# A change to a kernel

A Trainium2 kernel in raw Bass. Each change is traced through the code before it is run; then its result is given, and at the end why.

## The inputs

From the reference program:

~~~python
D_MODEL = 1024
BATCH = 1
SEQ = 256
DEPTH = 1
D_MIX = D_MODEL
D_CONV = D_MIX // 2
D_RET = D_MIX - D_CONV
N_RET_HEADS = 4
RET_HEAD_DIM = D_RET // N_RET_HEADS
CONV_WIDTH = 31
CHUNK = 128
D_FF = ((8 * D_MODEL // 3 + 255) // 256) * 256
D_PLE = 256
ROPE_BASE = 10000.0
EPS = 1e-6
D_IN = 2 * D_CONV + 4 * D_RET
DEPTH_2 = 2
GRID_W = 64
CTX_LEN = 256
N_MIXERS = 2
HEAD_DIM = 64
DA_HEADS = D_MODEL // (2 * HEAD_DIM)
NA_HEADS = D_MODEL // HEAD_DIM
NA_WIN_ROWS = 8
NA_WIN_COLS = 16
D_FF_2 = ((8 * D_MODEL + 3 * 256 - 1) // (3 * 256)) * 256
ROPE_THETA = 10000.0
Q_BLOCK = 128
_drawn_inputs = setup_inputs
def setup_inputs(seed=0):
    out = dict(first_inputs(seed))
    for name, value in second_inputs(seed + 1).items():
        if name != "x":
            out[name + "_2"] = value
    return out
def setup_inputs(seed=0):
    import zlib
    import numpy as np
    out = dict(_drawn_inputs(seed))
    spreads = {}
    factors = {'mix_pre_norm': 4.377,
     'conv_dw_b': 4.599,
     'conv_ln_w': 8.0,
     'conv_ln_b': 8.0,
     'mix_post_norm': 7.416,
     'ffn_pre_norm': 7.502,
     'ffn_post_norm': 8.0,
     'ple_post_norm': 8.0,
     'ada_b_2': 4.408,
     'norm_mix_2': 8.0,
     'norm_ffn_2': 5.067,
     'da_lambda_q1_2': 7.526,
     'da_lambda_k1_2': 8.0,
     'da_subln_2': 8.0,
     'na_rpb_2': 200.0,
     'norm_final_2': 23.274}
    for name, (base, spread) in spreads.items():
        noise = np.random.default_rng([zlib.crc32(name.encode()), seed]).standard_normal(out[name].shape)
        drawn = base * np.exp(spread * noise) if base else spread * noise
        out[name] = __import__('jax').numpy.asarray(drawn.astype(out[name].dtype))
    for name, factor in factors.items():
        out[name] = (out[name] * factor).astype(out[name].dtype)
    return out
~~~

## The kernel

This version passes the check below. Parts that the changes do not touch are left out, as marked.

~~~python
from contextlib import ExitStack
import numpy as np
import concourse.bass as bass
from concourse import mybir
F32 = mybir.dt.float32
F32R = mybir.dt.float32r
BF16 = mybir.dt.bfloat16
ALU = mybir.AluOpType
ACT = mybir.ActivationFunctionType
AX_X = mybir.AxisListType.X
P = 128
D = 1024
KT = D // P
SEQ = 256
NT = 2 * SEQ
# ... lines 16 to 18 left out
HALF = 4
SLOTS = 4
# ... lines 21 to 27 left out
PHASES = [("in_u", 4), ("in_f", 6), ("in_v", 2), ("out", 4), ("pp", 1), ("gu", 22), ("dn", 12), ("pg", 4)]
for _l in range(2):
    PHASES += [(f"q{_l}", 4), (f"k{_l}", 4), (f"v{_l}", 4), (f"wo{_l}", 4), (f"gu{_l}", 22), (f"dn{_l}", 12)]
class Phase:
    def __init__(self, name, step0, steps, pair0):
        self.name, self.step0, self.steps, self.pair0 = name, step0, steps, pair0
        self.per_pair = 3 if name.startswith("dn") else 1
        self.body = 1 if name == "pp" else 2 * self.per_pair
        self.iters = steps // self.body
        self.pairs = 0 if name == "pp" else steps // self.per_pair
def plan():
    out, step, pair = {}, 0, 0
    for name, steps in PHASES:
        out[name] = ph = Phase(name, step, steps, pair)
        step += steps
        pair += ph.pairs
# ... lines 44 to 46 left out
PP0 = 2 * PH["pp"].step0
PP_ROW = 2 * PH["pg"].step0 - 2
PP_BANKS = (0, 1, 0, 7)
RET_BANKS = (0, 1, 0, 1)
Q0, QP0 = 2 * PH["q0"].step0, PH["q0"].pair0
V1 = 2 * PH["v1"].step0
CHUNKS, CHUNK = 4, 6
WOVEN = CHUNK * (CHUNKS - 1)
ATT0 = 3 * DA_H
def chunk_unit(n):
    j, m, half = n // CHUNK, n % CHUNK // 2, n % 2
    return Q0 + 8 * m + 2 * j + half
# ... lines 59 to 63 left out
SUMMED = {"post1": "out", "fpost1": "dn", "ple1": "pg", "f0": "wo0", "m1": "dn0", "f1": "wo1", "final": "dn1"}
# ... lines 65 to 69 left out
_at = 0
for _n, _w in PCOLS:
    PAT[_n] = (_at, _w)
    _at += _w
NPAR = _at
ADA_UNITS = 6 * D // P
ADA_SLOTS = 4
GU_LOOP = 7
# ... lines 78 to 83 stand in the diff
    ADA_WOVEN[_n] = (_per, _slots, _at, _per * PH[_n].pairs)
    _at += _per * PH[_n].pairs
ADA_EARLY = ADA_WOVEN["gu0"][2]
assert _at == 2 * ADA_UNITS and ADA_EARLY == 5 * KT
def ada_row(a):
    return a + (0 if a < 2 * KT or a >= 5 * KT else KT if a < 4 * KT else -2 * KT)
def section(l, part):
    return KT * ([0, 1, 4, 2, 3, 5][part] if l == 0 else part)
# ... lines 92 to 104 left out
def build(nc, wall, wada, cond, xin, pin, par, tab, tab_ret, tab_rope, tab_mask, rpb, out):
    with ExitStack() as ctx:
        sems = {}
        def S(name):
            if name not in sems:
                sems[name] = ctx.enter_context(nc.semaphore(name))
            return sems[name]
# ... lines 112 to 117 left out
        def at(name, shape, offset, dt=F32):
            size = 4 * int(np.prod(shape[1:]))
            assert offset + size <= base + arena_bytes, (name, offset + size - base - arena_bytes)
            return nc.alloc_sbuf_tensor_at(name, shape, dt, offset=offset)
        def sb(name, shape, dt=F32):
            o = cursor[0]
            cursor[0] = (o + 4 * int(np.prod(shape[1:])) + 31) // 32 * 32
            return at(name, shape, o, dt)
        class Region:
            def __init__(self, offset, size):
                self.o, self.end = offset, offset + size
            def take(self, name, shape, dt=F32):
                o = self.o
                self.o = (o + 4 * int(np.prod(shape[1:])) + 31) // 32 * 32
                assert self.o <= self.end, (name, self.o - self.end)
# ... lines 133 to 140 stand in the diff
        wh = sb("wh", [P, SLOTS, HALF, 256], F32R)
        wl = sb("wl", [P, SLOTS, HALF, 256], F32R)
        rstd_at = cursor[0]
        rstd = sb("rstd", [P, SEQ])
        rcol = sb("rcol", [P, NT // P])
        ones = sb("ones", [P, P])
        ident = sb("ident", [P, P])
        mod = sb("mod", [P, 2, 48, 2])
        gsc = sb("gsc", [P, 2, 2, KT, 2])
        lam4 = sb("lam4", [P, 8])
        eps = sb("eps", [P, 1])
        idle = sb("idle", [P, 1])
        big_at = cursor[0]
        BIG = 4 * FT * NT * 2
        assert big_at + BIG <= base + arena_bytes, big_at + BIG - base - arena_bytes
        prm_at = (big_at + BIG + 31) // 32 * 32
        prm = at("prm", [P, NPAR], prm_at)
        sq = at("sq", [P, KT, NT], xs_at)
        yc = at("yc", [P, KT, SEQ], big_at)
# ... lines 160 to 165 stand in the diff
        u = r.take("u", [P, 16, SEQ])
        vb = r.take("vb", [P, 2, 512])
        up = r.take("up", [P, CONV_T, CONV_W - 1 + SEQ])
        cy = r.take("cy", [P, CONV_T, SEQ])
        sw = r.take("sw", [P, 8, SEQ])
        st = r.take("st", [P, RET_H, 384])
        on = r.take("on", [P, 2, RET_H, P])
        dt_ = r.take("dt_", [P, RET_H, 384])
        rcs = r.take("rcs", [P, 2, SEQ])
        ssq = r.take("ssq", [P, 8])
        csb = at("csb", [P, 2, D], big_at + BIG - 8 * D)
        ada = at("ada", [P, ADA_SLOTS, D], big_at + BIG - 8 * D - 4 * D * ADA_SLOTS)
        ada_late = at("ada_late", [P, 2, D], y_at + 8 * D)
# ... lines 179 to 181 left out
        mix = at("mix", [P, KT, SEQ], y_at)
# ... lines 183 to 194 left out
        qkl = at("qkl", [P, 2, 2, NT], qkl_at, F32R)
# ... lines 196 to 202 left out
        swh = at("sww", [P, KT, 2, SEQ], y_at)
# ... lines 204 to 210 left out
        sm1 = at("sm1", [P, 4, 8], rstd_at)
        qks = r.take("qks", [P, 2, SEQ + NT], F32R)
        qksl = r.take("qksl", [P, 2, SEQ + NT], F32R)
        o1 = at("o1", [P, 2, D], y_at)
        e1 = at("e1", [P, 2, 2, 512], y_at + 8 * D)
        mask = at("mask", [P, SEQ], y_at + 12 * D)
        ps = ctx.enter_context(nc.psum_tensor("ps", [P, 8, 512], F32))
# ... lines 218 to 222 left out
        bank_free = S("bank_free")
        def sums(name):
            return rstd_ps if name == "c0" else sums_ps
        def pair_banks(j, n, wide=False):
            if n == SEQ and wide:
                return ps[:, 2 * j:2 * j + 2, 0:SEQ]
            if n == SEQ:
                return ps[:, j, :].rearrange("p (a b) -> p a b", a=2)
            return ps[:, 2 * j:2 * j + 2, :]
        def tile_bank(j, o, n, wide=False):
            return ps[:, j, o * SEQ:o * SEQ + SEQ] if n == SEQ and not wide else ps[:, 2 * j + o, 0:n]
# ... lines 234 to 248 left out
        def run(eng, ph, body, peel=0):
# ... lines 250 to 256 left out
        def pair_done(eng, ph, i, pair):
            late = 1 if ph.name == "out" and pair == 0 else 0
            eng.wait_ge(units_done, i * (2 * ph.body) + (2 * ph.step0 + 2 * ph.per_pair * (pair + 1) + late + SLOTS))
# ... lines 260 to 296 left out
        def _(sp):
            def load(u_, slot, at_=None):
                sp.wait_ge(lo_ready, u_ + 1)
                sp.dma_start(raw[:, slot, :, :], wall[u_ if at_ is None else at_, :, :, :]).then_inc(landed[slot], 16)
# ... lines 301 to 308 left out
            def swap_halves(j):
                sp.wait_ge(bank_free, QP0 + 3 * j + 2 + 2)
# ... lines 311 to 327 left out
            def stream(u0, u1, name=None):
# ... lines 329 to 337 left out
                def body(i, moved):
# ... lines 339 to 441 left out
        def _(pool):
# ... lines 443 to 467 left out
            def rotate(head):
                hh, hd = head % 2, head
                pool.wait_ge(bank_free, QP0 + 3 * (head // 2) + 2 + 2)
# ... lines 471 to 484 left out
                nc.gpsimd.tensor_tensor(qkr[:, hh, :, 0:SEQ], qkr[:, hh, :, 0:SEQ], sww[:, :, hd, :], ALU.add)\
# ... lines 486 to 502 left out
            pool.wait_ge(bank_free, PH["v1"].pair0 + 2)
# ... lines 504 to 516 left out
        @block.scalar
        def _(act):
            def high(u_, n, slot):
                act.wait_ge(landed[slot], n * 16)
                act.wait_ge(units_done, u_ + 1)
                nc.scalar.activation(wh[:, slot, :, :], raw[:, slot, :, :], ACT.Copy).then_inc(hi_ready, 1)
            def high_step(ph, i, j):
                for half in range(2):
                    c = 2 * (ph.step0 + j + 1) + half
# ... lines 526 to 531 stand in the diff
                    high(u_, u_ // SLOTS + 1, u_ % SLOTS)
            def stream_only(ph, peel=0):
                def body(i):
                    for j in range(ph.body):
                        high_step(ph, i, j)
                run(act, ph, body, peel)
            preloads = [0]
            def preload(func):
                if preloads[0]:
# ... lines 541 to 547 left out
            def square_pair(ph, name, n, p, src=None):
# ... lines 549 to 552 left out
                if src is None:
                    pair_done(act, ph, 0, p)
                    src = pair_banks(p % 2, n)
                elif n == NT and p == 3:
                    for o in range(2):
                        if o == 0:
                            act.wait_ge(S("tile_ready"), 1 + (name == "m1"))
                        else:
                            act.wait_ge(bank_free, ph.pair0 + p + 3)
                        nc.scalar.activation(new[:, o, :], src[:, 2 * p + o, 0:n], ACT.Square).then_inc(S("sq_new"), 1)
                    return
                else:
                    act.wait_ge(bank_free, ph.pair0 + p + 3)
                    src = src[:, 2 * p:2 * p + 2, 0:n]
                nc.scalar.activation(new, src, ACT.Square).then_inc(S("sq_new"), 2)
# ... lines 568 to 574 stand in the diff
                root(name, n)
            def norm(name, src, n, h_count=None, t0=0):
                preload(ACT.Sqrt)
                for k in range(KT):
                    if name == "fpre1" and k == 6:
                        high(PP0 + 3, (PP0 + 3) // SLOTS + 1, (PP0 + 3) % SLOTS)
                    if h_count is not None:
                        act.wait_ge(S("h_ready"), h_count + k + 1)
                    nc.scalar.activation(sq[:, k, t0:n], src[:, k, t0:n], ACT.Square).then_inc(S("sq_ready"), 1)
                root(name, n, t0)
            def split(sem, count0, src, n, scale=None, between=None):
                for k in range(KT):
# ... lines 587 to 589 left out
                    nc.scalar.activation(xh[:, k, 0:n], src[:, k, 0:n], ACT.Copy,
                                         scale=1.0 if scale is None else scale[:, k:k + 1]).then_inc(S("xh_ready"), 1)
            def split_shifted(count0, l, shift, n):
                for k in range(KT):
                    act.wait_ge(S("xr_ready"), count0 + k + 1)
                    for c in range(n // SEQ):
                        t = slice(c * SEQ, c * SEQ + SEQ)
                        nc.scalar.activation(xh[:, k, t], y[:, k, t], ACT.Identity,
                                             bias=mod[:, l, section(l, shift) + k, c:c + 1]).then_inc(S("xh_ready"), 1)
            def split_part(count0, l, c, tiles, src):
                for k in tiles:
                    act.wait_ge(S("xr_ready"), count0 + k + 1)
                    nc.scalar.activation(xh[:, k, c * SEQ:c * SEQ + SEQ], src[:, k, :], ACT.Identity,
# ... lines 603 to 609 left out
            high(0, 1, 0)
            root("pre1", SEQ)
            high(1, 1, 1)
            act.wait_ge(S("prm_in"), 16)
            split("xr_ready", 0, y, SEQ, par_ap("mix_pre"))
            def condition_to(banks, parts=(0, 1)):
                for c in parts:
                    nc.scalar.activation(banks[c], csb[:, c, :].rearrange("p (a b) -> p a b", a=2), ACT.Copy)\
                        .then_inc(S("cond_psum"), 1)
            def take(ph, i, j, dst, src, func):
                pair_done(act, ph, i, j)
                act.wait_ge(bank_free, i * 2 + (ph.pair0 + j + 2))
                settled(act)
                nc.scalar.activation(dst, src, func).then_inc(bank_free, 1)
            for i in range(2):
                high_step(PH["in_u"], i, 0)
                if i == 0:
                    preload(ACT.Sigmoid)
                take(PH["in_u"], i, 0, u[:, 2 * i:2 * i + 2, :], pair_banks(0, SEQ), ACT.Sigmoid)
                high_step(PH["in_u"], i, 1)
            act.wait_ge(S("lam_dot"), 1)
            nc.scalar.activation(lam4[:, 2:4], lam4[:, 0:2], ACT.Exp).then_inc(S("lam_exp"), 1)
            def take_qkg(i):
                gate = isinstance(i, int)
                if gate:
                    act.wait_ge(bank_free, PH["in_f"].pair0 + 4 + 2)
# ... lines 636 to 648 left out
            nc.scalar.activation(csb[:], csb[:], ACT.Silu).then_inc(S("cond_ready"), 1)
            act.wait_ge(S("ret_in"), 32)
            nc.scalar.activation(rope_ps, rcs[:], ACT.Copy).then_inc(S("ret_table"), 1)
            for j in range(2):
                high_step(PH["in_v"], 0, j)
                take(PH["in_v"], 0, j, vb[:, :, 256 * j:256 * j + 256],
                     ps[:, 2 * j:2 * j + 1, :].rearrange("p a (b c) -> p (a b) c", b=2), ACT.Copy)
# ... lines 656 to 669 left out
            preload(ACT.Silu)
            for c in range(CONV_T, KT):
                act.wait_ge(S("mix_ret"), c // 2 - 1)
                nc.scalar.activation(xh[:, c, 0:SEQ], mix[:, c, :], ACT.Copy).then_inc(S("xh_ready"), 1)
            act.wait_ge(S("ln_scaled"), 1)
            for c in range(CONV_T):
                nc.scalar.activation(mix[:, c, :], cy[:, c, :], ACT.Silu, scale=par_ap("ln_w", c, 1),
                                     bias=par_ap("ln_b", c, 1)).then_inc(S("mix_conv"), 1)
                act.wait_ge(S("mix_conv"), c + 1)
                nc.scalar.activation(xh[:, c, 0:SEQ], mix[:, c, :], ACT.Copy).then_inc(S("xh_ready"), 1)
            act.dma_start(ptf[:], pin).then_inc(S("p_in"), 16)
            high_step(PH["out"], 0, 1)
# ... lines 682 to 686 left out
            nc.scalar.activation(pth[:], ptf[:], ACT.Copy).then_inc(S("p_hi"), 1)
            square_pair(PH["out"], "post1", SEQ, 1)
            high_step(PH["out"], 0, 2)
            preload(ACT.Sqrt)
            square_pair(PH["out"], "post1", SEQ, 2)
            high_step(PH["out"], 0, 3)
            high(PP0 + 2, (PP0 + 2) // SLOTS + 1, (PP0 + 2) % SLOTS)
# ... lines 694 to 696 left out
            def take_pp(pair):
                if pair < 3:
                    act.wait_ge(S("pp_ready"), pair + 1)
                else:
                    act.wait_ge(units_done, PP0 + 2 + SLOTS)
                nc.scalar.activation(ppo[:, 2 * pair:2 * pair + 2, :],
                                     ps[:, PP_BANKS[pair], :].rearrange("p (a b) -> p a b", a=2), ACT.Copy).then_inc(S("pp_taken"), 1)
            take_pp(0)
            norm("fpre1", h, SEQ, 0)
            split("xr_ready", KT, y, SEQ, None, {2: take_pp, 4: take_pp})
            second_step(PH["gu"])
            take_pp(3)
# ... lines 709 to 722 stand in the diff
                    preload(ACT.Silu)
                body(0, 1)
                with act.Fori(1, ph.iters) as i:
                    body(i)
            gate_up(PH["gu"], SEQ, 0)
            stream_summed(PH["dn"], "fpost1", SEQ)
            second_step(PH["pg"])
            split("h_ready", KT, h, SEQ)
            ph = PH["pg"]
            preload(ACT.Sigmoid)
            for p in range(4):
# ... lines 734 to 736 left out
                nc.scalar.activation(pair_banks(p % 2, SEQ), pair_banks(p % 2, SEQ), ACT.Sigmoid).then_inc(S("sigm_ready"), 1)
                if p < 3:
                    high_step(ph, 0, p + 1)
# ... lines 740 to 745 left out
            for l in range(2):
# ... lines 747 to 749 left out
                if l == 0:
                    preload(ACT.Exp)
                    for u_ in range(Q0 + 2, Q0 + CHUNK + 2):
                        high(u_, u_ // SLOTS + 1, u_ % SLOTS)
                else:
                    high_step(PH["q1"], 0, 0)
                    for k in range(KT):
                        split_part(6 * KT, 1, 1, (k,), y[:, :, SEQ:NT])
                        if k in (2, 3):
                            u_ = 2 * PH["q1"].step0 + 2 + k
                            high(u_, u_ // SLOTS + 1, u_ % SLOTS)
                    for j in range(2, PH["q1"].steps):
                        high_step(PH["q1"], 0, j)
# ... lines 763 to 830 left out
                else:
                    def nprobs(v):
                        for m in range(2):
                            act.wait_ge(S("npt_psum"), v * 2 + (m + 5))
                            act.wait_ge(S("npv_done"), v + 2)
                            nc.scalar.activation(pt1[:, m, :, :], ps[:, 4 + m, :].rearrange("p (a b) -> p a b", a=4), ACT.Copy)\
                                .then_inc(S("npt_ready"), 1)
                    def out_high(b):
                        for t in range(2):
                            act.wait_ge(S("no_t"), 2 * b + t + 1)
                            nc.scalar.activation(xh[:, 4 * b:4 * b + 4, t * P:t * P + P].rearrange("p a (r c) -> p a r c", c=64),
                                                 ps[:, t + 2 * b, :].rearrange("p (a r c) -> p a r c", a=4, c=64)[:, :, :, ::-1],
                                                 ACT.Copy).then_inc(S("oh_ready"), 1)
# ... lines 844 to 860 left out
                if l == 0:
                    for half in range(2):
                        condition_to(csb_late, (half,))
                        if half:
                            preload(ACT.Silu)
                        u_ = 2 * (PH["gu0"].step0 + 1) + half
                        high(u_, u_ // SLOTS + 1, u_ % SLOTS)
                gate_up(PH[f"gu{l}"], n, FT * (l + 1))
                stream_summed(PH[f"dn{l}"], ("m1", "final")[l], n, h)
        @block.tensor
        def _(pe):
            def unit_ready(ph, i, j, half):
                c = 2 * (ph.step0 + j) + half
                pe.wait_ge(lo_ready, i * (2 * ph.body) + (c + 1 + SLOTS))
                return c % SLOTS
            def banks_ready(ph, i, pair):
                pe.wait_ge(bank_free, i * 2 + (ph.pair0 + pair + 1))
            def three(o, wa, wb, xa, xb, start, stop):
# ... lines 879 to 884 stand in the diff
                        pair = j // ph.per_pair
                        if j % ph.per_pair == 0:
                            banks_ready(ph, i, pair)
                        for half in range(2):
                            slot = unit_ready(ph, i, j, half)
                            k0 = 2 * HALF * (j % ph.per_pair) + HALF * half
                            for o in range(2):
                                c = slice(o * P, o * P + P)
                                if within and isinstance(i, int) and (i, j) == (0, 0) and (half, o) in within:
                                    within[half, o]()
                                for kk in range(min(HALF, ktiles - k0)):
                                    k = k0 + kk
# ... lines 897 to 902 stand in the diff
                if first:
                    body(1)
                else:
                    run(pe, ph, body, ph.iters - 1 if within else 0)
            def tokens(ph, tiles, within):
                def body(i):
                    for j in range(2):
                        if j:
                            within()
                        banks_ready(ph, i, j)
                        for half in range(2):
                            slot = unit_ready(ph, i, j, half)
                            for t in range(tiles):
                                o = ps[:, 2 * j + t // 2, (t % 2) * 256:(t % 2) * 256 + 256]
                                for kk in range(HALF):
                                    k = HALF * half + kk
                                    xa, xb = xh[:, k, t * P:t * P + P], xl[:, k, t * P:t * P + P]
                                    s0, s1_ = k == 0 and t % 2 == 0, k == KT - 1
                                    nc.tensor.matmul(o, xa, wh[:, slot, kk, :], start=s0, stop=False, skip_group_check=True)
                                    nc.tensor.matmul(o, xb, wh[:, slot, kk, :], start=False, stop=False, skip_group_check=True)
                                    mm = nc.tensor.matmul(o, xa, wl[:, slot, kk, :], start=False, stop=s1_,
                                                          skip_group_check=True)
                            mm.then_inc(units_done, 1)
                run(pe, ph, body)
            def wide_tokens(ph, within):
                for n in range(8):
                    u_, block, quarter = V1 + n, n // 4, n % 4
                    pe.wait_ge(lo_ready, u_ + 1 + SLOTS)
                    for t in range(4):
                        if n == 0 and t % 2 == 0:
                            pe.wait_ge(bank_free, ph.pair0 + 1 + t // 2)
                        o = ps[:, 4 * block + t, :]
                        for kk in range(2):
                            k = 2 * quarter + kk
                            xa, xb = xh[:, k, t * P:t * P + P], xl[:, k, t * P:t * P + P]
                            wa, wb = wh[:, u_ % SLOTS, kk::2, :], wl[:, u_ % SLOTS, kk::2, :]
                            nc.tensor.matmul(o, xa, wa, start=k == 0, stop=False, skip_group_check=True)
                            nc.tensor.matmul(o, xb, wa, start=False, stop=False, skip_group_check=True)
                            mm = nc.tensor.matmul(o, xa, wb, start=False, stop=k == KT - 1, skip_group_check=True)
# ... lines 942 to 944 left out
            def keep_busy(count, bank):
                for _ in range(count):
                    nc.tensor.matmul(ps[:, bank, 0:SEQ], filler[:, 0:P], filler, start=True, stop=True, skip_group_check=True)
            filler = ones[:].bitcast(BF16)
            def norm_sum(name, n, t0=0, waiting=(0, 0, 0)):
# ... lines 950 to 953 left out
                def column(part, first, last):
                    for t in tokens_:
                        mm = nc.tensor.matmul(sums(name)[:, t:t + 1], part[:, t * P:t * P + P], ones[:, 0:1],
                                              start=first and t == tokens_[0], stop=last, skip_group_check=True)
# ... lines 958 to 963 left out
                elif name in SUMMED:
# ... lines 965 to 967 left out
                    pe.wait_ge(bank_free, PH[SUMMED[name]].pair0 + 5)
# ... lines 969 to 1006 left out
            pe.wait_ge(bank_free, PH["out"].pair0 + 1)
# ... lines 1008 to 1017 left out
            pe.wait_ge(bank_free, PH["out"].pair0 + 2)
# ... lines 1019 to 1049 left out
            def first_pairs():
                ph = PH["out"]
                for n, (half, j) in enumerate(((1, 0), (1, 1), (0, 0), (0, 1))):
                    if half:
                        banks_ready(ph, 0, j)
                    slot = unit_ready(ph, 0, n // 2, n % 2)
                    for o in range(2):
                        c = slice(o * P, o * P + P)
                        for kk in range(HALF):
                            k = HALF * half + kk
                            if o == 0 and j == 0:
                                pe.wait_ge(S("xl_ready"), KT + HALF * (1 - half) + kk + 1)
# ... lines 1062 to 1095 left out
            for l in range(2):
# ... lines 1097 to 1102 left out
                if l == 0:
                    def project(n, part):
                        pair, m, half = n // 2, n % CHUNK // 2, n % 2
                        slot, b = (Q0 + n) % SLOTS, 2 * (pair % 2)
                        if part == 0:
                            if half == 0:
                                pe.wait_ge(bank_free, QP0 + pair + 1)
# ... lines 1110 to 1118 left out
                        else:
                            for t in range(2 * part, 2 * part + 2):
                                o = ps[:, b + part, (t % 2) * 256:(t % 2) * 256 + 256]
                                for kk in range(HALF):
                                    k = HALF * half + kk
                                    xa, xb = xh[:, k, t * P:t * P + P], xl[:, k, t * P:t * P + P]
                                    nc.tensor.matmul(o, xa, wh[:, slot, kk, :], start=k == 0 and t % 2 == 0, stop=False,
                                                     skip_group_check=True)
                                    nc.tensor.matmul(o, xb, wh[:, slot, kk, :], start=False, stop=False, skip_group_check=True)
                                    mm = nc.tensor.matmul(o, xa, wl[:, slot, kk, :], start=False, stop=k == KT - 1,
                                                          skip_group_check=True)
                        if part == 1:
                            mm.then_inc(units_done, 1)
                    def reuse(w, sem, each):
                        if w == WOVEN + 1:
                            pe.wait_ge(bank_free, PH["wo0"].pair0 + 2)
# ... lines 1135 to 1157 left out
                    def values(w):
                        q, head, k3, b = w % 2, w // 3, w % 3, 7 - 4 * set_of(w)
                        reuse(w, "o_taken", 1)
                        pe.wait_ge(bank_free, QP0 + 3 * (head // 2) + 3 + 2)
# ... lines 1162 to 1201 left out
                else:
# ... lines 1203 to 1229 left out
                    def first_scores():
                        pe.wait_ge(bank_free, PH["v1"].pair0 + 4)
# ... lines 1232 to 1239 left out
                    def step(i, w):
# ... lines 1241 to 1247 left out
                        if first and w == 2:
                            pe.wait_ge(bank_free, PH["wo1"].pair0 + 2)
# ... lines 1250 to 1265 left out
        def _(dve):
# ... lines 1267 to 1292 left out
            def modulate(l, w, n):
# ... lines 1294 to 1299 left out
                def low(k):
                    for c, t in enumerate(parts):
                        xh_count[0] += 1
                        dve.wait_ge(S("xh_ready"), xh_count[0])
                        V.scalar_tensor_tensor(xl[:, k, t], y[:, k, t], mod[:, l, section(l, 3 * w) + k, c:c + 1],
                                               xh[:, k, t].bitcast(F32), ALU.add, ALU.subtract).then_inc(S("xl_ready"), 1)
                lagged(scaled, low, 2)
            def modulate_part(l, c, tiles, lows, to):
                t = slice(c * SEQ, c * SEQ + SEQ)
                tiles, lows = list(tiles), list(lows)
                for n_ in range(max(len(tiles), len(lows))):
# ... lines 1311 to 1313 left out
                    for k in lows[n_:n_ + 1]:
# ... lines 1315 to 1318 left out
                        V.scalar_tensor_tensor(xl[:, k, t], to[:, k, :], mod[:, l, section(l, 0) + k, c:c + 1],
                                               xh[:, k, t].bitcast(F32), ALU.add, ALU.subtract).then_inc(S("xl_ready"), 1)
# ... lines 1321 to 1341 left out
            def modulation(l, parts, gains):
# ... lines 1343 to 1350 left out
                for w, name in enumerate(("n_mix", "n_ffn")):
                    if 1 + 3 * w in parts:
                        o = section(l, 1 + 3 * w)
                        V.scalar_tensor_tensor(gsc[:, l, w, :, :], mod[:, l, o:o + KT, :], 1.0,
                                               par_ap(name, l * KT, KT).unsqueeze(2).to_broadcast([P, KT, 2]),
                                               ALU.add, ALU.mult).then_inc(S("gsc_ready"), 1)
# ... lines 1357 to 1365 left out
            def add_normed(src, gain):
# ... lines 1367 to 1369 left out
                def add(k):
                    post[0] += 1
                    dve.wait_ge(S("post_scaled"), post[0])
                    V.tensor_tensor(h[:, k, 0:SEQ], h[:, k, 0:SEQ], src[:, k, 0:SEQ], ALU.add).then_inc(S("h_ready"), 1)
                lagged(scaled, add, 1)
            def add_squares(name, n, p):
                new, acc = square_sums(name, n)
                dve.wait_ge(S("sq_new"), 8 * list(SUMMED).index(name) + 2 * p + 2)
                if n == NT:
                    if p:
                        link(V.tensor_tensor(acc, acc, new[:, 0, :], ALU.add))
                        V.tensor_tensor(acc, acc, new[:, 1, :], ALU.add).then_inc(S("acc_ready"), 1)
                        dve.wait_ge(S("acc_ready"), 3 * list(SUMMED).index(name) + p + 1)
                    else:
                        V.tensor_tensor(acc, new[:, 0, :], new[:, 1, :], ALU.add).then_inc(S("acc_ready"), 1)
# ... lines 1385 to 1390 left out
                if p < 2:
                    V.tensor_tensor(acc_ps, new[:, 1, :], acc_ps, ALU.add).then_inc(S("acc_ready"), 1)
                else:
                    V.tensor_tensor(acc, new[:, 1, :], acc_ps, ALU.add).then_inc(S("acc_ready"), 1)
                dve.wait_ge(S("acc_ready"), 3 * list(SUMMED).index(name) + p + 1)
            post = [0]
            def take(ph, n, dst):
                def body(i):
                    for j in range(2):
                        pair_done(dve, ph, i, j)
                        V.tensor_scalar(dst[:, bass.ds(i * 4 + 2 * j, 2), 0:n], pair_banks(j, n), 1.0, None, ALU.mult)\
                            .then_inc(bank_free, 1)
                run(dve, ph, body)
            def take_summed(ph, dst, norm):
                for p in range(4):
# ... lines 1406 to 1412 left out
                    V.tensor_scalar(dst[:, 2 * p:2 * p + 2, 0:SEQ], pair_banks(p % 2, SEQ), 1.0, None, ALU.mult)\
                        .then_inc(bank_free, 1)
# ... lines 1415 to 1417 left out
            def take_tokens(ph, tiles, dst):
                def body(i):
                    for j in range(2):
                        condition(ph.name, i, j)
                        pair_done(dve, ph, i, j)
                        V.tensor_scalar(dst[:, :, bass.ds(i * 512 + 256 * j, 256)],
                                        ps[:, 2 * j:2 * j + tiles // 2, :].rearrange("p a (b c) -> p (a b) c", b=2),
                                        1.0, None, ALU.mult).then_inc(bank_free, 1)
                run(dve, ph, body)
            def take_wide(block, dst):
                dve.wait_ge(units_done, V1 + 4 * (block + 1) + SLOTS)
                for t in range(0, 4, 2):
                    V.tensor_scalar(dst[:, t:t + 2, 512 * block:512 * block + 512], ps[:, 4 * block + t:4 * block + t + 2, :],
                                    1.0, None, ALU.mult).then_inc(bank_free, 1)
            def take_gated(ph, n, l, w, norm):
                for p in range(4):
# ... lines 1434 to 1437 left out
                    for o in range(2):
                        k = 2 * p + o
                        for c in range(n // SEQ):
                            t = slice(c * SEQ, c * SEQ + SEQ)
                            row = section(l, 2 + 3 * w) + k
                            ins = V.scalar_tensor_tensor(h[:, k, t], tile_bank(p % 2, o, n)[:, t], mod[:, l, row, c:c + 1],
                                                         h[:, k, t], ALU.mult, ALU.add)
                        if n == NT and p == 3 and o == 0:
                            ins.then_inc(S("tile_ready"), 1)
                    ins.then_inc(bank_free, 1)
            def gate_up(ph, n, f0):
                def body(i):
                    for j in range(2):
                        if ph.name == "gu" and isinstance(i, int):
                            condition("gx", 0, 0, [3 * (i - GU_LOOP) + s for s in GX_ROWS[j]])
# ... lines 1453 to 1460 stand in the diff
                                        fh[n][:, f1, :].rearrange("p a b -> p (a b)").bitcast(F32),
                                        ALU.subtract).then_inc(S("f_lo"), 1)
                run(dve, ph, body, ph.iters - GU_LOOP if ph.name == "gu" else 0)
            recip("pre1", SEQ)
            dve.wait_ge(S("prm_in"), 16)
            scale_in(h, SEQ, par_ap("mix_pre"))
            dve.wait_ge(S("xl_ready"), KT)
            for m in range(2):
# ... lines 1469 to 1471 left out
            V.tensor_reduce(lam4[:, 0:2], y[:, 0:2, 0:64], AX_X, ALU.add).then_inc(S("lam_dot"), 1)
            ph = PH["in_u"]
            cw0 = PAT["conv_w"][0]
            def take_gated_half(i):
                pair_done(dve, ph, i, 1)
                dve.wait_ge(bank_free, ph.pair0 + 2 * i + 3)
                V.tensor_tensor(up[:, 2 * i:2 * i + 2, CONV_W - 1:], pair_banks(1, SEQ), u[:, 2 * i:2 * i + 2, :],
                                ALU.mult).then_inc(bank_free, 1)
            def taps(i, t0, t1):
                done = 2 * CONV_W * i
                def tap(t, t_):
                    for c in (2 * i, 2 * i + 1):
                        dve.wait_ge(S("conv_tap"), t * 2 + (2 * t_ + done + c % 2 - 1))
                        V.scalar_tensor_tensor(conv_ps[:, c, :], up[:, c, bass.ds(t + t_, SEQ)],
                                               prm[:, bass.ds(t + (t_ + cw0 + c * CONV_W), 1)],
                                               conv_ps[:, c, :], ALU.mult, ALU.add).then_inc(S("conv_tap"), 1)
# ... lines 1488 to 1492 left out
            for i in range(2):
                if i == 0:
                    take_gated_half(0)
                dve.wait_ge(bank_free, ph.pair0 + 2 * i + 4)
                for c in (2 * i, 2 * i + 1):
                    V.tensor_scalar(conv_ps[:, c, :], up[:, c, 0:SEQ], par_ap("conv_w", c * CONV_W, 1), par_ap("conv_b", c, 1),
                                    ALU.mult, ALU.add).then_inc(S("conv_tap"), 1)
# ... lines 1500 to 1506 left out
                for c in (2 * i, 2 * i + 1):
                    dve.wait_ge(S("conv_tap"), 2 * CONV_W * i + 2 * last + c % 2 - 1)
                    V.scalar_tensor_tensor(cy[:, c, :], up[:, c, last:last + SEQ], par_ap("conv_w", c * CONV_W + last, 1),
                                           conv_ps[:, c, :], ALU.mult, ALU.add).then_inc(S("conv_tap"), 1)
# ... lines 1511 to 1513 left out
            for n_, c in enumerate((0, 4, 2, 6)):
# ... lines 1515 to 1519 left out
                V.tensor_tensor(at_u, turned_ps, sw[:, tiles, :], ALU.add).then_inc(S("ret_roped"), 1)
# ... lines 1521 to 1529 left out
            for t in range(2):
                dve.wait_ge(S("ret_sq"), t + 1)
                V.tensor_reduce(ssq[:, RET_H * t:RET_H * t + RET_H], on[:, t, :, :], AX_X, ALU.add).then_inc(S("ret_ssq"), 1)
# ... lines 1533 to 1556 left out
            V.tensor_reduce(c0_acc, sq[:, :, SEQ:NT].rearrange("p k t -> p t k"), AX_X, ALU.add).then_inc(S("c0_squares"), 1)
# ... lines 1558 to 1573 left out
            for p in range(4):
# ... lines 1575 to 1577 left out
                V.tensor_tensor(ppo[:, 2 * p:2 * p + 2, :], ppo[:, 2 * p:2 * p + 2, :], pair_banks(p % 2, SEQ), ALU.mult)\
                    .then_inc(bank_free, 1)
# ... lines 1580 to 1583 left out
            for l in range(2):
# ... lines 1585 to 1589 left out
                if l == 0:
                    def take_pair(pair):
                        j, m, b = pair // 3, pair % 3, 2 * (pair % 2)
                        dve.wait_ge(units_done, Q0 + 2 * pair + 2 + SLOTS)
                        src = ps[:, b:b + 2, :]
                        if m < 2:
                            V.tensor_scalar(qk[:, m, 2 * j:2 * j + 2, :], src, 1.0, None, ALU.mult).then_inc(bank_free, 1)
                        else:
                            V.tensor_scalar(vv[:, :, 256 * j:256 * j + 256], src.rearrange("p a (b c) -> p (a b) c", b=2),
                                            1.0, None, ALU.mult).then_inc(bank_free, 1)
# ... lines 1600 to 1678 left out
                else:
                    def take_query(p):
# ... lines 1681 to 1683 left out
                        V.tensor_scalar(to, src, 0.125, None, ALU.mult).then_inc(bank_free, 1)
# ... lines 1685 to 1692 left out
                    for t in range(2):
                        V.tensor_tensor(bias[:, t, :, :], bias[:, t, :, :], mask[:].unsqueeze(1).to_broadcast([P, NA_H, SEQ]),
                                        ALU.add).then_inc(S("masked"), 1)
                    def nmax(i, w):
# ... lines 1697 to 1699 left out
                        pair = ps[:, 2 * q:2 * q + 2, :]
# ... lines 1701 to 1756 left out
def shape_tables():
# ... lines 1758 to 1774 left out
    half = np.concatenate([ar, ac, ar, ac])
# ... lines 1776 to 1787 left out
def kernel(**inputs):
# ... lines 1789 to 1797 left out
    for l in range(2):
# ... lines 1799 to 1803 left out
        gu = g["ffn_w_gate_up_2"][l]
# ... lines 1805 to 1833 left out
~~~

## The check

Each version is built for the chip and then run in the instruction-level simulator with its race detector on. The run must end, and the outputs must be finite and agree with the reference within bounds. A version can fail by a data race, a semaphore race, a deadlock, NaN or inf, wrong values, a read of memory that it has not written, or a refusal by the build. The simulator fills memory that was never written with NaN and refuses most reads of bytes that still belong to an earlier tile.

## Change 1, to the kernel above

~~~diff
--- before.py
+++ after.py
@@ -78,6 +78,7 @@
 ADA_WOVEN = {"out": (1, 2, 0, 2), "gu": (1, 2, 2, 2 * GU_LOOP), "gx": (3, 4, 2 + 2 * GU_LOOP, 3 * (PH["gu"].iters - GU_LOOP))}
 OUT = (1, 3, 0, 2, 4, 5, 6, 7)
 GX_ROWS = ((0, 1), (2,))
+JOINED = ('gu1',)
 IN_U = (0, 1, 4, 5, 2, 3, 6, 7)
 _at = sum(ADA_WOVEN["gx"][2:])
 for _n, _per, _slots in (("dn", 3, 3), ("gu0", 2, 2), ("dn0", 3, 2)):
@@ -133,8 +134,8 @@
                 return at(name, shape, o, dt)
         h = sb("h", [P, KT, NT])
         xs_at = cursor[0]
-        xh = sb("xh", [P, KT, NT], F32R)
-        xl = sb("xl", [P, KT, NT], F32R)
+        xhl = sb("xhl", [P, 2, KT, NT], F32R)
+        xh, xl = xhl[:, 0, :, :], xhl[:, 1, :, :]
         y = sb("y", [P, KT, NT])
         y_at = cursor[0] - 4 * KT * NT
         raw = sb("raw", [P, SLOTS, HALF, 256])
@@ -160,6 +161,7 @@
         fh = {SEQ: at("fh1", [P, FT, SEQ], big_at, F32R), NT: at("fh2", [P, FT, NT], big_at, F32R)}
         fl = {SEQ: at("fl1", [P, FT, SEQ], big_at + 4 * FT * SEQ, F32R),
               NT: at("fl2", [P, FT, NT], big_at + 4 * FT * NT, F32R)}
+        sf = at("sf", [P, 2, 2, NT], y_at)
         sil = at("sil", [P, 2, NT], y_at)
         ft = at("ft", [P, 2, NT], y_at + 8 * NT)
         r = Region(big_at, BIG)
@@ -526,6 +528,9 @@
                     if isinstance(i, int) and c + 2 * ph.body * i >= UNITS:
                         return
                     high(i * (2 * ph.body) + c, i * (2 * ph.body // SLOTS) + (c // SLOTS + 1), c % SLOTS)
+            def high_half(ph, i, j, half):
+                c = 2 * (ph.step0 + j + 1) + half
+                high(i * (2 * ph.body) + c, i * (2 * ph.body // SLOTS) + (c // SLOTS + 1), c % SLOTS)
             def second_step(ph):
                 for half in range(2):
                     u_ = 2 * (ph.step0 + 1) + half
@@ -568,7 +573,8 @@
             def stream_summed(ph, name, n, src=None):
                 preload(ACT.Sqrt)
                 for j in range(ph.steps):
-                    high_step(ph, 0, j)
+                    if j or "gu" + ph.name[2:] not in JOINED:
+                        high_step(ph, 0, j)
                     if j and j % ph.per_pair == 0:
                         square_pair(ph, name, n, j // ph.per_pair - 1, src)
                 square_pair(ph, name, n, 3, src)
@@ -709,14 +715,23 @@
             def gate_up(ph, n, f0):
                 def body(i, ahead=0):
                     for j in range(2):
-                        if j >= ahead:
+                        split = ph.name in JOINED
+                        if j >= ahead and not split:
                             high_step(ph, i, j)
                         pair_done(act, ph, i, j)
                         act.wait_ge(S("f_lo"), i * 2 + (f0 + j + 1))
-                        nc.scalar.activation(sil[:, j, 0:n], tile_bank(j, 0, n), ACT.Silu).then_inc(S("silu_ready"), 1)
+                        if split:
+                            nc.scalar.activation(sf[:, :, j, SEQ:NT], ps[:, 2 * j:2 * j + 2, SEQ:NT], ACT.Copy)\
+                                .then_inc(S(f"small_{ph.name}"), 1)
+                            high_half(ph, i, j + 1, 0)
+                            act.wait_ge(S(f"joined_{ph.name}"), i * 2 + (j + 1))
+                        nc.scalar.activation(sil[:, j, 0:n], tile_bank(j, 0, n, split), ACT.Silu)\
+                            .then_inc(S("silu_ready"), 1)
                         act.wait_ge(bank_free, i * 2 + (ph.pair0 + j + 3))
                         settled(act)
                         nc.scalar.activation(fh[n][:, i * 2 + j, :], ft[:, j, 0:n], ACT.Copy).then_inc(S("f_hi"), 1)
+                        if split:
+                            high_half(ph, i, j + 1, 1)
                 if ph.name == "gu1":
                     second_step(ph)
                 if ph.name != "gu0":
@@ -879,6 +894,10 @@
                 nc.tensor.matmul(o, wa, xa, start=start, stop=False, skip_group_check=True)
                 nc.tensor.matmul(o, wa, xb, start=False, stop=False, skip_group_check=True)
                 return nc.tensor.matmul(o, wb, xa, start=False, stop=stop, skip_group_check=True)
+            def joined(o, wa, wb, k):
+                nc.tensor.matmul(o, wa, xhl[:, :, k, 0:SEQ], start=k == 0, stop=False, skip_group_check=True)
+                return nc.tensor.matmul(o[:, SEQ:2 * SEQ], wb, xh[:, k, 0:SEQ], start=False, stop=k == KT - 1,
+                                        skip_group_check=True)
             def features(ph, n, a=xh, b=xl, ktiles=KT, fresh=None, wide=False, within=None, first=0):
                 def body(i):
                     for j in range(ph.body):
@@ -897,6 +916,9 @@
                                     if fresh and o == 0 and pair == 0:
                                         sem, n0, each = fresh
                                         pe.wait_ge(S(sem), n0 + each * (k + 1))
+                                    if ph.name in JOINED:
+                                        mm = joined(ps[:, 2 * pair + o, :], wh[:, slot, kk, c], wl[:, slot, kk, c], k)
+                                        continue
                                     mm = three(tile_bank(pair, o, n, wide), wh[:, slot, kk, c], wl[:, slot, kk, c],
                                                a[:, k, 0:n], b[:, k, 0:n], k == 0 and (n == NT or wide or o == 0), k == ktiles - 1)
                             mm.then_inc(units_done, 1)
@@ -1453,8 +1475,13 @@
                         else:
                             condition(ph.name, i, j)
                         dve.wait_ge(S("f_lo"), i * 2 + (f0 + j + 1))
+                        if ph.name in JOINED:
+                            dve.wait_ge(S(f"small_{ph.name}"), i * 2 + (j + 1))
+                            V.tensor_tensor(pair_banks(j, n, True), pair_banks(j, n, True), sf[:, :, j, SEQ:NT], ALU.add)\
+                                .then_inc(S(f"joined_{ph.name}"), 1)
                         dve.wait_ge(S("silu_ready"), i * 2 + (f0 + j + 1))
-                        V.tensor_tensor(ft[:, j, 0:n], sil[:, j, 0:n], tile_bank(j, 1, n), ALU.mult).then_inc(bank_free, 1)
+                        V.tensor_tensor(ft[:, j, 0:n], sil[:, j, 0:n], tile_bank(j, 1, n, ph.name in JOINED), ALU.mult)\
+                            .then_inc(bank_free, 1)
                         dve.wait_ge(S("f_hi"), i * 2 + (f0 + j + 1))
                         f1 = bass.ds(i * 2 + j, 1)
                         V.tensor_tensor(fl[n][:, f1, :].rearrange("p a b -> p (a b)"), ft[:, j, 0:n],
~~~

### Trace

**Step 1. Hunks, in order.**
- A new tuple `JOINED = ('gu1',)` is added.
- `xh` and `xl` become views of one tensor `xhl` `[P, 2, KT, NT]` F32R.
- `sf` `[P, 2, 2, NT]` is placed at `y_at`, where `sil` and `ft` already lie.
- `high_half` is added: one unit of `high_step`.
- `stream_summed` skips `high_step(ph, 0, 0)` for `dn1`.
- ACT's `gate_up`: copy to `sf`, `small_gu1` +1, wait on `joined_gu1`, Silu from the wide bank, weight conversion moved to after `pair_done`.
- PE: `joined` does two matmuls per k into a whole bank `2 * pair + o`.
- DVE: wait on `small_gu1`, add in PSUM, `joined_gu1` +1, product from the wide bank.

**Step 2. The views.** `xhl` takes 2·8·512·4 = 32768 bytes per partition, the sum of the two old 16384-byte tensors, so no offset moves. `xh` sits at `xs_at`, still under `sq`. Printed uses slice with three indices and then `bitcast` or `rearrange`, which an access pattern takes. Uses in left-out lines cannot be checked.

**Step 3. Width in layer 1.** `joined` handles only 0:SEQ. Is n = SEQ for `gu1`? The printed `out_high` writes `xh` at `t * P` for t in 0, 1 only: 256 tokens for `wo1`. The line that sets `n` is left out; everything printed agrees with SEQ, and `sf`'s `SEQ:NT` slices also assume it.

**Step 4. The matmul.** The moving operand `xhl[:, :, k, 0:SEQ]` is 2 × 256 = 512 columns, and the output `ps[:, 2 * pair + o, :]` is 512 fp32, one bank. The passing `wide_tokens` already feeds a `[P, 2, 256]` operand into a 512-column bank. The columns 0:256 collect wa·xh; 256:512 collect wa·xl, then `o[:, SEQ:2 * SEQ]` adds wb·xh. Their sum is the three products of `three`. `start=k == 0` clears one bank; each o has its own bank, so no second group loses its bits. The second matmul at k=0 has `start=False` and lands on columns whose bits the first has just set, so it adds. The Trainium skill's page "PSUM — Partial Sum Buffer" states both rules.

**Step 5. Which banks.** Pair 0 uses banks 0, 1; pair 1 uses 2, 3. The old layout used bank j only. `banks_ready` asks `bank_free` ≥ g+1 for global pair g; with the two initial credits that the other counts imply, pair g−2 is released. Inside the phase that is the same bank set. At entry, could `wo1` pair 3 still sit in bank 1 when pair 0 of `gu1` writes it? `gu1` needs `xh` and `xl` from the norm of an `h` that includes pair 3, and `norm_sum` waits `bank_free` ≥ `pair0 + 5`; ACT's last squares wait `pair0 + p + 3`. The data chain covers it. At exit, `dn1` pair 0 takes bank 0, released with `gu1` pair 20; pair 1 takes bank 1, after pair 21. The placement of `sums_ps` and `acc_ps` is left out; f1's use of them is over before the inputs exist.

**Step 6. Bytes of `sf`.** It spans 2·2·512·4 = 8192 bytes at `y_at`, exactly over `sil` (4096) and `ft` (4096). Do they collide? `sf[:, o, j, SEQ:NT]` covers `4096·o + 2048·j + 1024` to `+2047`. `sil[:, j, 0:256]` covers `2048·j` to `+1023`; `ft[:, j, 0:256]` covers `4096 + 2048·j` to `+1023`. The pieces interleave without sharing a byte. The last tenants of the upper halves before `gu1` are `y` tokens 256:512 and `o1`. `o1` feeds the attention output before `wo1`, and `split_part` consumed those `y` tokens; both precede the f1 norm. `e1`, `ada_late` and `mask` start at 8192 bytes or later.

**Step 7. Handshake, first trip.** Pair 0: ACT passes `pair_done`, copies banks 0, 1 columns 256:512 into `sf`, `small` = 1. DVE waits 1, adds in place, `joined` = 1. ACT waits 1, Silu reads bank 0; DVE waits `silu_ready` and multiplies with bank 1. The DVE product reads what the DVE add wrote: same-engine order does not suffice, but `silu_ready` follows `joined_gu1`, an increment on the add's completion. Pair 1 asks for 2; i=5, j=0 asks for 11 after ten pairs plus its own; the last pair asks for 22. Each semaphore has one writer. `sf[.., j, ..]` is rewritten two pairs later, after ACT already waited for the add that read it.

**Step 8. Operand rules.** The DVE add has one PSUM input and one SBUF input and writes fp32 to PSUM; shapes are `[P, 2, 256]` throughout, since `pair_banks(j, SEQ, True)` gives `ps[:, 2j:2j+2, 0:SEQ]`. The copy reads two banks on ACT. While ACT copies, DVE waits, and while DVE adds, ACT converts weights in SBUF only. PE meanwhile writes the other two banks.

**Step 9. Weight order.** `second_step(gu1)` converts step 1. Then pair g calls `high_half(ph, i, j + 1, half)`: c = 2·(step0 + j + 2) + half, step g+2. Pair 0 gives step 2, pair 1 step 3, pair 11 (i=5, j=1) step 13, and pair 21 step 23. Steps 22 and 23 are `dn1` steps 0 and 1. `stream_summed` skips j=0, which would have converted `dn1` step 1 again; j=1 gives `dn1` step 2. No unit is missing or doubled.

**Step 10. Can it hang?** Is a conversion asked for before its slot is free? `high` needs `units_done` ≥ u+1, meaning unit u−4, which is step g, the same half; `pair_done` for g has already passed. The load needs `lo_ready` of u−4, already consumed by PE. PE's step g+1 was converted during pair g−1, so PE does not depend on ACT finishing g. DVE waits for `small`, which ACT issues before waiting on anything from DVE's pair g. No cycle results.

**Step 11. Names and tables.** The local `split` in `body` hides a function that the body does not call. Copy is in every activation set, so Silu's table stays valid.

**Step 12. Forecast.** No fault was found. The riskiest access is the `sf` write over the `sil`/`ft` region; the `SEQ:NT` slice closes it, with `act.wait_ge(S(f"joined_{ph.name}"), i * 2 + (j + 1))` ordering reuse. The remaining doubt is left-out lines on `n`, `xh` uses and the free semaphores. The version is expected to pass.

Verdict before the run: it passes the check (chance of passing: 85 in 100).

### Result

The version deadlocked.

~~~text
DeadlockException: Deadlock detected!
simulate(): machine quiescent with 52 timeline(s) still parked — deadlock:
  core 0 I-10593: parked on SemWait { wait: SyncWait { sync_type: semaphore, id: 106, ant_name: Some("units_done"), wait_mode: sem_ge_imm, wait_value: Some(314), wait_reg: None }, receive_overhead_ns: 7 }
  core 0 I-1305: parked on SemWait { wait: SyncWait { sync_type: semaphore, id: 104, ant_name: Some("hi_ready"), wait_mode: sem_ge_reg, wait_value: None, wait_reg: Some("Pool_tmp_1302") }, receive_overhead_ns: 35 }
  core 0 I-3069: parked on SemWait { wait: SyncWait { sync_type: semaphore, id: 112, ant_name: Some("bank_free"), wait_mode: sem_ge_imm, wait_value: Some(132), wait_reg: None }, receive_overhead_ns: 4 }
[cut]
~~~

## Trying a fix

The parked waits sit at the end: `units_done` ≥ 314 is `pair_done` for `dn1` pair 3 (286 + 24 + 4), and `bank_free` ≥ 132 is 126 + 6. Separately, Pool waits on `hi_ready`, its value held in a register; the rest is cut. The new guard in `stream_summed` builds `"gu" + ph.name[2:]`. `dn1` gives `gu1`, but so does `wo1`, which `SUMMED` lists for `f1`; a left-out line likely passes it there. Its j=0 call is then skipped, so units 236 and 237 (`wo1` step 1) are never converted. `hi_ready` ends at 308 of 310. ACT's lead lets later conversions stand in until units 308 and 309, leaving `units_done` at 312. The repair must skip only the `dn` phase after a joined one; the guard is the sole place that confuses them.

~~~diff
--- before.py
+++ after.py
@@ -574,5 +574,5 @@
                 preload(ACT.Sqrt)
                 for j in range(ph.steps):
-                    if j or "gu" + ph.name[2:] not in JOINED:
+                    if j or ph.name.replace("dn", "gu") not in JOINED:
                         high_step(ph, 0, j)
                     if j and j % ph.per_pair == 0:
~~~

Now `wo1` keeps its own name, is not in `JOINED`, and converts its step 1 again; `dn1` still maps to `gu1` and skips the step that pair 21 converted. The conversions sum to 310. No byte or semaphore is added. A remaining risk is a wrong value that the deadlock hid, in `sf` over `sil` and `ft` or in left-out uses of `xh`; the printed ranges and waits speak against it. Chance of passing: 88 in 100.

The patched version passed the check.

The run confirms that the one-line guard restores what was missing and that `sf`, the wider banks and the handshake pass with it; on a chip it was not run. That `wo1` reaches `stream_summed` was a guess at a left-out line, marked likely, and the pass bears it out. The patch cures the fault and gives up nothing: the joined matmuls and the moved conversions stay. The printed lines show no second place to mend.

## Why change 1 failed

A step's conversion may be dropped only in a phase where another call makes it. The printed calls in `gate_up` do so for `dn1` step 1 and for nothing in `wo1`. Before the change `stream_summed` called `high_step(ph, 0, j)` for each j of whatever phase it served, so no name could matter. On a chip the same increments would be missing and the run would hang (not run).

The trace in hindsight. Step 9 went wrong, after step 1 had already narrowed the line to "skips `high_step(ph, 0, 0)` for `dn1`". Step 9 counted units only from `gu1` into `dn1` and closed with "No unit is missing or doubled". It never evaluated the condition for the other phases that `stream_summed` serves.

The calls for `dn`, `dn0` and `dn1` are printed; any call for `wo0` or `wo1` is in left-out lines, but the patched version changes the test's outcome for `wo1` alone among the names in `SUMMED`, so its passing shows that `wo1` is served. `SUMMED` lists the candidates: `out`, `dn`, `pg`, `wo0`, `dn0`, `wo1`, `dn1`, of which `out` and `pg` call `high_step` themselves in printed lines. The expression gives `gut`, `gu`, `gu`, `gu0`, `gu0`, `gu1`, `gu1`; two of the seven match.

Step 10's "No cycle results" is too narrow: this hang needs no cycle, only increments that nobody issues. Step 12's forecast falls with it. The arithmetic for `gu1`'s own pairs and `dn1`'s steps holds.

To carry over. When a change skips work in a shared helper by a test on a phase's name, evaluate that test for every phase the helper serves, and for each match find who does the skipped conversion. With counted semaphores one missing increment shifts every later match and may show only at the end.
